# A change to a kernel

A Trainium2 kernel in Tile. Each change is traced through the code before it is run; then its result is given, and at the end why.

## The inputs

From the reference program:

~~~python
D_MODEL = 1024
BATCH = 1
SEQ = 512
DEPTH = 1
PLE_DIM = 256
N_ATT_HEADS = 8
ATT_HEAD_DIM = 64
ATT_WIDTH = N_ATT_HEADS * ATT_HEAD_DIM
KV_RANK = 128
N_IDX_HEADS = 8
IDX_HEAD_DIM = 64
TOPK_MAX = 256
Q_BLOCK = 128
D_CONV = 512
CONV_GROUPS = 8
CONV_K = 3
D_FF = 2816
FFN_CONV_K = 3
N_BRANCHES = 2
LN_EPS = 1e-5
DEEPNORM_ALPHA = (2.0 * DEPTH) ** 0.25
DEEPNORM_BETA = (8.0 * DEPTH) ** -0.25
IN_SPLITS = (ATT_WIDTH, KV_RANK, N_IDX_HEADS * IDX_HEAD_DIM, IDX_HEAD_DIM, N_IDX_HEADS,
             D_CONV, D_CONV, D_CONV, D_MODEL, D_MODEL)
IN_WIDTH = sum(IN_SPLITS)
kernel_name = "hybrid_dsa_shortconv_convffn_deepnorm_ple"
_drawn_inputs = setup_inputs
def setup_inputs(seed: int = 0) -> dict:
    key = jax.random.key(seed)
    ks = iter(jax.random.split(key, 40))
    f32 = jnp.float32
    def nrm(shape, scale):
        return jax.random.normal(next(ks), shape, f32) * scale
    def gain(shape):
        return 1.0 + 0.02 * jax.random.normal(next(ks), shape, f32)
    def bias(shape):
        return 0.02 * jax.random.normal(next(ks), shape, f32)
    L = DEPTH
    beta = DEEPNORM_BETA
    return {
        "x": jax.random.normal(next(ks), (BATCH, SEQ, D_MODEL), f32),
        "p": jax.random.normal(next(ks), (DEPTH, BATCH, SEQ, PLE_DIM), f32),
        "ln_emb_g": gain((D_MODEL,)),
        "ln_emb_b": bias((D_MODEL,)),
        "w_in": nrm((L, D_MODEL, IN_WIDTH), D_MODEL ** -0.5),
        "b_gate": bias((L, N_BRANCHES, D_MODEL)),
        "kv_norm_g": gain((L, KV_RANK)),
        "w_uk": nrm((L, N_ATT_HEADS, KV_RANK, ATT_HEAD_DIM), KV_RANK ** -0.5),
        "w_uv": nrm((L, N_ATT_HEADS, KV_RANK, ATT_HEAD_DIM), KV_RANK ** -0.5 * beta),
        "k_idx_ln_g": gain((L, IDX_HEAD_DIM)),
        "k_idx_ln_b": bias((L, IDX_HEAD_DIM)),
        "mix_conv_w": nrm((L, CONV_K, D_CONV), CONV_K ** -0.5),
        "mix_conv_b": bias((L, D_CONV)),
        "w_br_att": nrm((L, ATT_WIDTH, D_MODEL), ATT_WIDTH ** -0.5 * beta),
        "w_br_conv": nrm((L, D_CONV, D_MODEL), D_CONV ** -0.5 * beta),
        "w_o": nrm((L, D_MODEL, D_MODEL), D_MODEL ** -0.5 * beta),
        "ln1_g": gain((L, D_MODEL)),
        "ln1_b": bias((L, D_MODEL)),
        "w_ffn_up": nrm((L, D_MODEL, 2 * D_FF), D_MODEL ** -0.5),
        "ffn_conv_w": nrm((L, FFN_CONV_K, 2 * D_FF), FFN_CONV_K ** -0.5),
        "ffn_conv_b": bias((L, 2 * D_FF)),
        "w_ffn_down": nrm((L, D_FF, D_MODEL), D_FF ** -0.5 * beta),
        "w_ple_gate": nrm((L, D_MODEL, D_MODEL), D_MODEL ** -0.5),
        "b_ple_gate": bias((L, D_MODEL)),
        "w_ple": nrm((L, PLE_DIM, D_MODEL), PLE_DIM ** -0.5 * beta),
        "ln2_g": gain((L, D_MODEL)),
        "ln2_b": bias((L, D_MODEL)),
    }
def setup_inputs(seed=0):
    import zlib
    import numpy as np
    out = dict(_drawn_inputs(seed))
    spreads = {}
    factors = {'ln_emb_g': 2.675,
     'ln_emb_b': 2.842,
     'b_gate': 8.0,
     'kv_norm_g': 8.0,
     'w_uk': 3.701,
     'w_uv': 2.835,
     'k_idx_ln_g': 8.0,
     'k_idx_ln_b': 8.0,
     'mix_conv_b': 38.811,
     'w_br_att': 2.845,
     'ln1_g': 2.821,
     'ln1_b': 2.809,
     'ffn_conv_b': 7.129,
     'b_ple_gate': 64.0,
     'ln2_g': 7.835,
     'ln2_b': 7.848}
    for name, (base, spread) in spreads.items():
        noise = np.random.default_rng([zlib.crc32(name.encode()), seed]).standard_normal(out[name].shape)
        drawn = base * np.exp(spread * noise) if base else spread * noise
        out[name] = jnp.asarray(drawn.astype(out[name].dtype))
    for name, factor in factors.items():
        out[name] = (out[name] * factor).astype(out[name].dtype)
    return out
~~~

## The kernel

This version passes the check below. Parts that the changes do not touch are left out, as marked.

~~~python
from contextlib import ExitStack
import concourse.bass as bass
import concourse.tile as tile
from concourse import mybir
from concourse._compat import with_exitstack
from concourse.masks import make_identity
F32 = mybir.dt.float32
F32R = mybir.dt.float32r
AF = mybir.ActivationFunctionType
OP = mybir.AluOpType
P = 128
S = 512
D = 1024
NB = S // P
# ... lines 15 to 31 left out
class Chunk:
    def __init__(self, k, src, resident=False, lo="v", after=0, cols=1024, lead=None):
        self.k, self.src, self.resident, self.lo_eng, self.after = k, src, resident, lo, after
        self.cols = slice(*cols) if isinstance(cols, tuple) else slice(0, cols)
        self.lead = k.LEAD if lead is None else lead
# ... lines 37 to 39 left out
    def dma(self):
        self.raw = self.k.wpool.tile([P, 1024], F32, name=f"wr{self.n}", tag="wr", bufs=self.k.RAW)
        self.k.nc.sync.dma_start(self.raw[:, self.cols], self.src[:, self.cols])
    def split(self):
        k, nc = self.k, self.k.nc
        if self.resident:
            self.hi = k.k4(f"wh{self.n}", F32R)
            self.lo = k.k4(f"wl{self.n}", F32R)
        else:
            self.hi = k.wpool.tile([P, 1024], F32R, name=f"wh{self.n}", tag="wh", bufs=k.WHL)
            self.lo = k.wpool.tile([P, 1024], F32R, name=f"wl{self.n}", tag="wl", bufs=k.WHL)
        hi, lo, raw = (t[:, self.cols] for t in (self.hi, self.lo, self.raw))
        nc.scalar.copy(hi, raw)
        k.low(self.lo_eng, lo, raw, hi)
class Kern:
    RAW = 4
    WHL = 4
    LEAD = 3
    NK4 = 28
    SIDE_NS = 3600
    SUM_AT = 30
    ATT_AT = (-2, 0, 2, 4, 6, 7, 8, 10, 12, 13, 14)
    def __init__(self, ctx, tc, a, out):
        self.ctx, self.tc, self.nc, self.a, self.out = ctx, tc, tc.nc, a, out
        self._n = 0
        self.wpool = ctx.enter_context(tc.tile_pool(name="wpool", bufs=1))
# ... lines 66 to 71 left out
        self._n += 1
        return self._n
    def k4(self, name, dt=F32, shape=(P, 1024)):
        return self.main.tile(list(shape), dt, name=name, tag="k4", bufs=self.NK4)
# ... lines 76 to 82 stand in the diff
            t = self.ps("xT")
# ... lines 84 to 95 stand in the diff
        return self.psum.tile([P, 512], F32, name=f"{name}_{self.counter()}", tag="ps", bufs=8)
    def sm(self, name, shape, dt=F32, bufs=1):
        return self.small.tile(list(shape), dt, name=f"{name}_{self.counter()}", tag=name, bufs=bufs)
    def low(self, eng, lo, raw, hi):
        (self.nc.vector if eng == "v" else self.nc.gpsimd).tensor_tensor(lo, raw, hi.bitcast(F32), op=OP.subtract)
    def evac_split(self, hi, lo, src):
        self.nc.scalar.copy(hi, src)
        self.nc.vector.tensor_tensor(lo, src, hi.bitcast(F32), op=OP.subtract)
    def evac_split_by_pool(self, name, hi, lo, src):
        t = self.k2(name)
        self.nc.scalar.copy(t, src)
        self.nc.scalar.copy(hi, src)
        self.nc.gpsimd.tensor_tensor(lo, t, hi.bitcast(F32), op=OP.subtract)
# ... lines 109 to 113 left out
    def mm3_pair(self, heads, qs, n):
        for qp, kp in ((0, 0), (0, 1), (1, 0)):
            for o, q, k, half in heads:
                rows = slice(half * 64, half * 64 + 64)
                self.nc.tensor.matmul(o, q[rows, qp, qs], k[rows, kp, :n], start=qp + kp == 0, stop=qp == 1)
        return [x[0] for x in heads]
    def rstd(self, var):
        nc = self.nc
        v = self.sm("veps", [P, 1], bufs=4)
        nc.vector.tensor_scalar(v, var, EPS, None, op0=OP.add)
# ... lines 124 to 129 left out
    def ln_stats(self, z, st=None, halves=(0, 1)):
        nc = self.nc
        if st is None:
# ... lines 133 to 136 left out
    def ln_aggr(self, st):
# ... lines 138 to 142 left out
        nc.vector.tensor_scalar(nm, mv[:, 0:1], -1.0, None, op0=OP.mult)
        nmr = self.sm("nmr", [P, 1], bufs=4)
        nc.gpsimd.tensor_tensor(nmr, nm, r, op=OP.mult)
        return mv, r, nmr
# ... lines 147 to 153 left out
    def setup(self):
        nc, a = self.nc, self.a
        self.xb = [self.k4(f"x{b}") for b in range(NB)]
        self.pT = self.k4("pT", F32, (P, 2, S))
        self.wple = self.k4("wple", F32, (P, 2, 512))
        self.wx_raw = [self.k4(f"wxr{i}", F32, (P, 4, 200)) for i in range(2)]
# ... lines 160 to 168 left out
        for b in range(2, NB):
# ... lines 170 to 177 left out
        self.tri = self.k4("tri", F32, (P, S))
# ... lines 179 to 185 left out
        for b in range(1, NB):
            self.madd[b] = self.sm(f"madd{b}", [P, (b + 1) * P])
    def start(self):
# ... lines 189 to 229 left out
        def low(g, q):
            hi, lo = (self.hTt[q][:, :, i, 256 * g:256 * g + 256] for i in range(2))
            nc.vector.tensor_tensor(lo, hx[g, q], hi.bitcast(F32), op=OP.subtract)
        def ple(b):
            o = self.ps("ple")
            tb = slice(b * P, (b + 1) * P)
# ... lines 236 to 246 left out
        def small_proj(b, between=None):
            o = self.ps("ckv")[:, :400]
            tb = slice(b * P, (b + 1) * P)
# ... lines 250 to 262 left out
        def small_norm(bs):
# ... lines 264 to 281 left out
            def rest():
                for i, b in enumerate(bs):
# ... lines 284 to 287 left out
                    for k in range(2):
                        nc.vector.scalar_tensor_tensor(kn[:, k], kn[:, 2], r[:, 1, i:i + 1], self.kib,
                                                       op0=OP.mult, op1=OP.add)
                    cn = self.sm("cn", [P, R], bufs=4)
                    nc.vector.scalar_tensor_tensor(cn, o[:, :R], r[:, 0, i:i + 1], self.kvg, op0=OP.mult, op1=OP.mult)
                    nc.scalar.copy(self.ckn[:, 0, b], cn)
# ... lines 294 to 296 left out
        def small_T(b):
# ... lines 298 to 300 left out
            tb = slice(b * P, (b + 1) * P)
            nc.tensor.transpose(self.ck_ps[:, tb], cn, self.ident)
            nc.tensor.transpose(self.ki_ps[:, tb], kn[:, :2].rearrange("p a d -> p (a d)"), self.ident)
# ... lines 304 to 329 left out
        self.advance(0, 1)
# ... lines 331 to 337 left out
        self.advance(0, 2)
# ... lines 339 to 353 left out
        self.advance(0, 4)
# ... lines 355 to 358 left out
        self.advance(0, 5)
        rest()
        for b in range(NB):
# ... lines 362 to 364 left out
        def finish():
            self.ckT = self.k4("ckT", F32R, (P, 2, S))
            self.kiT = self.k4("kiT", F32R, (P, 2, S))
            for b in range(NB):
                small_T(b)
            self.evac_split(self.kiT[:, 0], self.kiT[:, 1], self.ki_ps)
            self.evac_split(self.ckT[:, 0], self.ckT[:, 1], self.ck_ps)
        self.small_keys = finish
    def fm(self, chunk, n=slice(0, S), nm="fm", o=None):
        o = self.ps(nm)[:, :n.stop - n.start] if o is None else o
        w = [t.rearrange("p (k m) -> p k m", k=KC) for t in (chunk.hi, chunk.lo)]
        for c in range(KC):
            self.mm3(o, w[0][:, c], w[1][:, c], self.hT[c][:, 0, n], self.hT[c][:, 1, n],
                     c == 0, c == KC - 1)
        return o
    def plan(self):
        nc, a = self.nc, self.a
# ... lines 382 to 387 stand in the diff
            self.chunks.append(c)
            return c
        def step(fn, ws=()):
            i = len(self.steps)
            for w in ws:
                if w.need is None:
                    w.need = i
                w.last = i
            self.steps.append(fn)
        def wa(i, **kw):
            return chunk(a["w_a"][i], **kw)
        self.qiT, self.qaT = [], []
        LATE = slice(P, S)
        def qidx(j, w):
            def f():
                o = self.fm(w, LATE, "qi")
                t = self.k4(f"qi{j}", F32R, (P, 2, S - P))
                self.evac_split(t[:, 0], t[:, 1], o)
                self.qiT.append(t)
            return f
        def qatt(j, w):
            def f():
                o = self.fm(w, nm="qa")
                t = self.k4(f"qa{j}", F32R, (P, 2, S))
                self.evac_split_by_pool(f"qac{j}", t[:, 0], t[:, 1], o)
                self.qaT.append(t)
            return f
        self.first_half = []
        def in_halves(fn, w):
            ab = [slice(0, 256), slice(256, S)]
# ... lines 418 to 423 left out
            self.first_half.append(first)
            return second
        self.score = {}
        def scores(b, heads):
            SB = (b + 1) * P
            if b not in self.score:
                self.score[b] = self.k4(f"score{b}", F32, (P, SB))
            sc = self.score[b]
            os = self.mm3_pair([(self.ps("raw")[:, :SB], self.qiT[h // 2], self.kiT, h % 2) for h in heads],
                               slice((b - 1) * P, b * P), SB)
            for h, o in zip(heads, os):
                rl = self.k2(f"rl{b}_{h}")[:, :SB]
                nc.scalar.activation(rl, o, AF.Relu, scale=SCALE)
                prev = self.tri[:, S - SB:] if h == 0 else sc
                nc.vector.scalar_tensor_tensor(sc, rl, self.widx[b][:, h:h + 1], prev,
                                               op0=OP.mult, op1=OP.add)
        def topk(b):
# ... lines 441 to 450 left out
            nc.vector.tensor_scalar(self.madd[b], cur, LIMIT, DROP, op0=OP.is_ge, op1=OP.mult)
            self.ready.add(b)
            yield SB
        def topks():
            for b in range(1, NB):
# ... lines 456 to 460 left out
        def uk_prep():
            raw = self.k2("wuk_raw")
            nc.scalar.dma_start(raw, a["w_uk"])
            self.wuk = self.k4("wuk", F32R, (P, 2, 512))
            nc.scalar.copy(self.wuk[:, 0], raw)
            nc.gpsimd.tensor_tensor(self.wuk[:, 1], raw, self.wuk[:, 0].bitcast(F32), op=OP.subtract)
        def kproj():
            for j in range(4):
                o = self.ps("kT")
                js = slice(j * P, (j + 1) * P)
                self.mm3(o, self.wuk[:, 0, js], self.wuk[:, 1, js], self.ckT[:, 0], self.ckT[:, 1], True, True)
                t = self.k4(f"kT{j}", F32R, (P, 2, S))
                self.evac_split(t[:, 0], t[:, 1], o)
                self.kT.append(t)
        self.olat = {}
        self.attT = []
        def att_a(g, b):
            SB = (b + 1) * P
            qs = slice(b * P, (b + 1) * P)
# ... lines 480 to 512 left out
        def att_c(g, b, pTs):
# ... lines 514 to 518 left out
            tb = slice(b * P, (b + 1) * P)
# ... lines 520 to 536 left out
            def f():
                if n - 3 in (3, 7):
                    att_d((n - 3) // 4)
                if 0 <= n - 2 < len(seq):
                    g, b = seq[n - 2]
                    att_c(g, b, self.att_state.pop(("b", n - 2)))
                if 0 <= n - 1 < len(seq):
                    g, b = seq[n - 1]
                    self.att_state["b", n - 1] = att_b(g, b, self.att_state.pop(("a", n - 1)))
                if 0 <= n < len(seq):
                    g, b = seq[n]
                    while b not in self.ready:
                        next(self.side)
                    self.att_state["a", n] = att_a(g, b)
# ... lines 551 to 560 left out
        def conv_mix(dst, src, j):
            v = self.vec
            w = [v[:, NV_MW + j + 4 * i:NV_MW + j + 4 * i + 1] for i in range(3)]
            nc.scalar.activation(dst, src, AF.Identity, bias=v[:, NV_MB + j:NV_MB + j + 1], scale=w[2])
            for i in (1, 0):
# ... lines 566 to 568 left out
                nc.gpsimd.tensor_tensor(dst[:, 2 - i:], dst[:, 2 - i:], t[:, :n], op=OP.add)
        def cvc(o, j):
            t = self.k2(f"cvc{j}")
            nc.scalar.copy(t, o)
            self.cv["c"] = t
        def cvx(o, j):
            u = self.k2(f"cvu{j}")
            nc.vector.tensor_tensor(u, o, self.cv["c"], op=OP.mult)
# ... lines 577 to 579 left out
        def cvb(o, j):
            y = self.k2(f"cvy{j}")
            nc.vector.tensor_tensor(y, o, self.cv["t"], op=OP.mult)
            d = self.k4(f"cvT{j}", F32R, (P, 2, S))
            nc.scalar.copy(d[:, 0], y)
            nc.gpsimd.tensor_tensor(d[:, 1], y, d[:, 0].bitcast(F32), op=OP.subtract)
            self.cvT.append(d)
        fns = dict(c=cvc, x=cvx, b=cvb)
        def conv(kind, j, w):
            def f():
                fns[kind](self.fm(w, nm="cv"), j)
# ... lines 591 to 593 left out
        def gate(j, which, w):
            def f():
                o = self.fm(w, nm="gt")
                if which == 0:
                    self.gs[j] = [None, o]
                    return
                pa, pc = self.gs[j][1], o
                if j < 2:
                    s = [self.k2(f"sig{j}{i}") for i in range(2)]
                else:
                    t = self.k4(f"sig{j}", F32, (P, 2, S))
                    s = [t[:, 0], t[:, 1]]
                for i, src in ((0, pa), (1, pc)):
                    col = NV_GATE + 8 * i + j
                    nc.scalar.activation(s[i], src, AF.Sigmoid, bias=self.vec[:, col:col + 1])
                self.gs[j] = s
            return f
        def branch(jj, which, w):
            src = (self.attT, self.cvT)[which]
            def f():
                wh, wl = (t.rearrange("p (j k m) -> p j k m", j=2, k=4) for t in (w.hi, w.lo))
                for i in range(2):
                    j = 2 * jj + i
                    s = self.gs[j]
                    o = self.ps("br")
                    for c in range(4):
                        self.mm3(o, wh[:, i, c], wl[:, i, c], src[c][:, 0], src[c][:, 1], c == 0, c == 3)
                    nc.vector.tensor_tensor(s[which], o, s[which], op=OP.mult)
                    if which == 0:
                        nc.vector.tensor_tensor(s[0], s[0], s[1], op=OP.add)
                        d = self.k4(f"mT{j}", F32R, (P, 2, S))
                        nc.scalar.copy(d[:, 0], s[0])
                        nc.gpsimd.tensor_tensor(d[:, 1], s[0], d[:, 0].bitcast(F32), op=OP.subtract)
                        self.mT.append(d)
                        del self.gs[j]
            return f
        def tok_mm(o, w, kk, act, b, start, stop, n=slice(0, 512)):
            tb = slice(b * P, (b + 1) * P)
            wh, wl = (t.rearrange("p (k n) -> p k n", k=2)[:, kk, n] for t in (w.hi, w.lo))
            nc.tensor.matmul(o, act[:, 0, tb], wh, start=start, stop=False)
            nc.tensor.matmul(o, act[:, 0, tb], wl, start=False, stop=False)
            nc.tensor.matmul(o, act[:, 1, tb], wh, start=False, stop=stop)
        def wb(i, **kw):
            return chunk(a["w_b"][i], **kw)
        def and_scores(j, fn):
            def f():
                fn()
                if j < 0:
                    self.small_keys()
                    return
                for b in (3, 2, 1):
                    scores(b, range(2 * j, 2 * j + 2))
            return f
        early = [(wa(8 + i, lo="pv"[i], resident=True), kind) for i, kind in enumerate("cx")]
        for w, kind in early:
            w.second = in_halves(lambda o, kind=kind: fns[kind](o, 0), w)
        for j in range(4):
            fn = qidx(j, w := wa(j))
            step(and_scores(j - 2, fn) if j else fn, [w])
        for i, (w, kind) in enumerate(early):
# ... lines 654 to 661 stand in the diff
            def f():
                fn()
                kproj()
            return f
        at_first = len(self.steps)
        order = [("b", 0)] + [("q", j) for j in range(4)] + [(kind, j) for j in range(1, 4) for kind in "cxb"]
        att_at = {len(order) + at: n for n, at in enumerate(self.ATT_AT)}
        order += [("g", 0, 0), ("g", 0, 1), ("g", 1, 0), ("g", 1, 1), ("r", 0, 1),
                  ("g", 2, 0), ("g", 2, 1), ("g", 3, 0), ("g", 3, 1), ("r", 1, 1), ("g", 4, 0), ("g", 4, 1),
                  ("g", 5, 0), ("g", 5, 1), ("r", 2, 1), ("r", 0, 0), ("r", 1, 0), ("r", 2, 0)]
# ... lines 672 to 681 stand in the diff
                fn = qatt(o[1], w)
            else:
                w = wa(8 + 3 * o[1] + "cxb".index(o[0]), lo="p")
                fn = conv(*o, w)
# ... lines 686 to 688 left out
            n = att_at.get(i)
            if n is not None:
                fn = with_att(n, fn)
            if n == 4:
                uv = chunk(a["w_uv"], resident=True)
                ws.append(uv)
            step(fn, ws)
# ... lines 696 to 702 stand in the diff
            self.bcast("ln_emb_g", D, ge)
            self.bcast("ln_emb_b", D, be)
            for t in (ge, be):
                nc.scalar.mul(t, t, ALPHA)
            for b in range(NB):
                t = self.k4(f"hr{b}")
                nc.sync.dma_start(t, self.hdram[b])
                nc.gpsimd.tensor_tensor(t, t, ge, op=OP.mult)
                nc.gpsimd.tensor_tensor(t, t, be, op=OP.add)
                self.hr.append(t)
        def ln1_load():
            self.g1, self.b1 = self.k4("g1"), self.k4("b1")
            self.bcast("ln1_g", D, self.g1)
            self.bcast("ln1_b", D, self.b1)
        self.preps.setdefault(at_first + max(att_at) + 2, []).append(res_load)
        self.acc = {}
        def wo_half0(kk, w):
            def f():
                if kk == 0:
                    ln1_load()
                    for b in range(NB):
                        self.acc[b] = self.ps("wo")
                for i in range(2):
                    for b in range(NB):
                        tok_mm(self.acc[b], w, i, self.mT[2 * kk + i], b, kk == 0 and i == 0, kk == 3 and i == 1)
                if kk == 3:
                    self.st1 = {}
                    for b in range(NB):
                        z = self.hr[b]
                        nc.vector.tensor_tensor(z[:, :512], self.acc[b], z[:, :512], op=OP.add)
                        self.st1[b] = self.ln_stats(z, halves=(0,))
            return f
        def ln1(b):
            z = self.hr[b]
            mv, r, nmr = self.ln_aggr(self.st1[b])
            nc.vector.scalar_tensor_tensor(z, z, mv[:, 0:1], self.g1, op0=OP.subtract, op1=OP.mult)
            nc.vector.scalar_tensor_tensor(z, z, r, self.b1, op0=OP.mult, op1=OP.add)
            self.h1.append(z)
# ... lines 741 to 747 stand in the diff
                for kk in range(4):
                    for i in range(2):
                        tok_mm(o, ws[kk], i, self.mT[2 * kk + i], b, kk == 0 and i == 0, kk == 3 and i == 1)
                z = self.hr[b]
                nc.vector.tensor_tensor(z[:, 512:], o, z[:, 512:], op=OP.add)
                self.ln_stats(z, self.st1[b], halves=(1,))
                ln1(b)
                if b >= 1:
                    ln1_T(b - 1)
            return f
        for kk in range(4):
            w = wb(kk)
            step(wo_half0(kk, w), [w])
        ws = [wb(4 + kk, resident=kk > 1, lo="p" if kk > 1 else "v") for kk in range(4)]
        for b in range(NB):
            step(wo_half1(b, ws), ws)
        def ple1(pc, w):
            def f():
                self.pw = [[self.k4(f"pw{h}{i}", F32, (P, 2, 512)) for i in range(2)] for h in range(2)]
                for i in range(2):
                    nc.sync.dma_start(self.pw[0][i], self.pwdram[i].rearrange("p (b n) -> p b n", b=2))
                act = [[t.rearrange("p (k t) -> p k t", k=2)[:, k] for t in (pc.hi, pc.lo)] for k in range(2)]
                for b in range(NB):
                    tb = slice(b * P, (b + 1) * P)
                    o = self.ps("ple")
                    for k in range(2):
                        wh, wl = (t.rearrange("p (k n) -> p k n", k=2)[:, k] for t in (w.hi, w.lo))
                        self.mm3(o, act[k][0][:, tb], act[k][1][:, tb], wh, wl, k == 0, k == 1)
                    nc.scalar.copy(self.pw[1][b // 2][:, b % 2], o)
            return f
        pc, w = chunk(a["p_T"]), wb(9)
        step(ple1(pc, w), [pc, w])
        at_ple = len(self.steps)
        def ple_gate(half, b, ws):
            def f():
                if half == 0 and b == 0:
                    self.bpg = self.k4("bpg")
                    self.bcast("b_ple_gate", D, self.bpg)
                o = self.ps("pg")
                for kk in range(4):
                    for i in range(2):
                        tok_mm(o, ws[kk], i, self.hT[2 * kk + i], b, kk == 0 and i == 0, kk == 3 and i == 1)
                rest = gated(half, b, o)
                if b == 0:
                    ln1_T(3)
                rest()
            return f
        def gated(half, b, o):
            hs = slice(half * 512, half * 512 + 512)
            s = self.k2(f"pg{half}{b}")
            nc.vector.tensor_tensor(s, o, self.bpg[:, hs], op=OP.add)
            nc.scalar.activation(s, s, AF.Sigmoid)
            pw = self.pw[half][b // 2][:, b % 2]
            nc.gpsimd.tensor_tensor(pw, s, pw, op=OP.mult)
            h = self.h1[b][:, hs]
            return lambda: nc.vector.scalar_tensor_tensor(h, h, ALPHA, pw, op0=OP.mult, op1=OP.add)
        def ple_gate1(kk, w):
            def f():
                if kk == 0:
                    self.acc = {b: self.ps("pg") for b in range(NB)}
                for b in range(NB):
                    for i in range(2):
                        tok_mm(self.acc[b], w, i, self.hT[2 * kk + i], b, kk == 0 and i == 0, kk == 3 and i == 1)
                if kk == 3:
                    for r in [gated(1, b, self.acc[b]) for b in range(NB)]:
                        r()
            return f
        ws = [wb(10 + kk, resident=True, lo="p") for kk in range(4)]
        for b in range(NB):
            step(ple_gate(0, b, ws), ws)
        for kk in range(4):
            w = wb(14 + kk)
            step(ple_gate1(kk, w), [w])
# ... lines 821 to 824 left out
        def slot(tiles, i, name, dt=F32):
            if i % 4 == 0:
                tiles.append(self.k4(f"{name}{i // 4}", dt, (P, 4, 256)))
            return tiles[i // 4][:, i % 4]
        def conv_up(j, which, o):
# ... lines 830 to 832 left out
            if which == 0:
                self.ff[j] = t
                self.later.append(lambda: nc.scalar.activation(t, t, AF.Silu))
            else:
                self.later.append(lambda: parts(j, self.ff.pop(j), t))
        def do_later():
# ... lines 839 to 841 left out
        def parts(j, g, t):
# ... lines 843 to 848 left out
            v.tensor_tensor(first, g[:, :256], t[:, :256], op=OP.mult)
            v.tensor_tensor(second, g[:, 256:], t[:, 256:], op=OP.mult)
            if late:
                v.tensor_tensor(p["T2"], p["T1"], second, op=OP.subtract)
                v.tensor_tensor(p["T3"], second, p["T3"], op=OP.subtract)
                nc.gpsimd.tensor_tensor(p["T4"], p["T2"], first, op=OP.add)
            else:
                hi, lo = (slot(x, i, n, F32R) for x, n in zip(self.split["B11"], ("B11h", "B11l")))
                nc.scalar.copy(hi, first)
                nc.gpsimd.tensor_tensor(p["T1"], second, first, op=OP.subtract)
                v.tensor_tensor(lo, first, hi.bitcast(F32), op=OP.subtract)
        def ffn(j, which, w):
            def f():
                o = self.fm(w, nm="ff")
                do_later()
# ... lines 864 to 870 stand in the diff
            g, u = a["w_a"][36 + 2 * j], a["w_a"][37 + 2 * j]
            def f():
                if i == 0:
                    nc.sync.dma_start(wsum[j][0][:, :512], u[:, :512])
                    nc.sync.dma_start(wsum[j][0][:, 512:], g[:, :512])
                else:
                    nc.sync.dma_start(wsum[j][1][:, :512], g[:, 512:])
                    nc.sync.dma_start(wsum[j][1][:, 512:], g[:, :512])
            return f
        def weight_add(j, i):
            u, (s0, s1) = a["w_a"][37 + 2 * j], wsum[j]
# ... lines 882 to 887 stand in the diff
                t, x, y, minus = ((b11, b11, b12, False), (b12, b22, b12, False),
                                  (b22, b11, b22, True), (b21, b22, b21, True))[n]
                if minus:
                    nc.vector.scalar_tensor_tensor(t, x, -1.0, y, op0=OP.mult, op1=OP.subtract)
                else:
                    nc.vector.tensor_tensor(t, x, y, op=OP.subtract)
            return f
        def row_parts(n):
            def f():
                b = self.hblock[((0, 0), (0, 1), (1, 1), (1, 0))[n]]
                hi, lo = (self.k4(f"hs{x}{n}", F32R, (P, 4, 256)) for x in "hl")
                nc.scalar.copy(hi, b)
                nc.vector.tensor_tensor(lo, b, hi.bitcast(F32), op=OP.subtract)
                self.hsum[n] = [(hi[:, c], lo[:, c]) for c in range(4)]
            return f
        self.hsum = {}
        def block_mm(o, w, at, rows, start, stop):
            wh, wl = (t.rearrange("p (k m) -> p k m", k=KC)[:, 4 * at:4 * at + 4] for t in (w.hi, w.lo))
# ... lines 906 to 910 left out
        def by_blocks(j, n, w):
            def rows(g, h):
                return [(self.hT[4 * g + c][:, 0, 256 * h:256 * h + 256], self.hT[4 * g + c][:, 1, 256 * h:256 * h + 256])
                        for c in range(4)]
            def f():
                if n == 0:
                    self.blocks[j] = [self.ps("ffb")[:, :256] for _ in range(3)] + [self.k2(f"c{i}{j}") for i in range(2)]
                x, y, z, cg, cu = self.blocks[j]
                A, B = slice(0, 256), slice(256, 512)
                if n == 0:
                    block_mm(x, w, 0, rows(0, 0), True, False)
                    nc.scalar.copy(cg[:, A], x)
                    block_mm(y, w, 1, rows(1, 0), True, True)
                    nc.vector.tensor_tensor(cg[:, A], cg[:, A], y, op=OP.add)
                elif n == 1:
                    block_mm(z, w, 0, self.hsum[0], True, False)
                    nc.scalar.mul(cu[:, B], z, -1.0)
                    block_mm(x, w, 1, self.hsum[2], False, False)
                    nc.scalar.copy(cg[:, B], x)
                    do_later()
                elif n == 2:
                    block_mm(z, w, 0, rows(1, 1), False, True)
                    nc.vector.tensor_tensor(cg[:, B], cg[:, B], z, op=OP.add)
                    block_mm(x, w, 1, self.hsum[1], False, False)
                    nc.vector.tensor_tensor(cu[:, B], cu[:, B], x, op=OP.subtract)
                    conv_up(j, 0, cg)
                else:
                    block_mm(x, w, 1, self.hsum[3], False, True)
                    nc.scalar.mul(cu[:, A], x, -1.0)
                    del self.blocks[j]
                    conv_up(j, 1, cu)
            return f
# ... lines 943 to 949 left out
                "abcd": lambda i: sd["acd"][i]}
        def sum_copy(n, i):
            return lambda: nc.sync.dma_start(sd[n][i], wd[base[n], i])
        def sum_add(n, i):
# ... lines 954 to 982 stand in the diff
        TAILC = 4
        PRODUCTS = ((wd[0], "B11", "X"), (wd[1], "B21", "Y"), (sd["acd"], "T2", "X"), (wd[3], "T4", "W"),
                    (sd["ac"], "T3", "X"), (sd["cd"], "T1", "Z"), (sd["abcd"], "B22", "V"))
        self.banks, self.mv2 = {}, {}
        F0, F1 = slice(0, 512), slice(512, 1024)
        def take_part(name, q):
            n = 4 if q < 2 else HALF - 8
            if name in ("B21", "T1"):
# ... lines 991 to 993 left out
                hi, lo = (t[:, 4 * q:4 * q + 4] for t in self.in_hT)
            else:
                hi, lo = (self.k4(f"{name}{x}{q}", F32R, (P, 4, 256)) for x in "hl")
            for t, ts in zip((hi, lo), self.split.setdefault(name, ([], []))):
                ts.append(t)
            raw = self.part[name][q]
            nc.scalar.copy(hi[:, :n], raw[:, :n])
            self.low("v", lo[:, :n], raw[:, :n], hi[:, :n])
        def load_last():
            self.st2 = {b: self.sm("st2", [P, 4, 6], bufs=4)[:, :4 if b == NB - 1 else 2] for b in range(NB)}
            self.g2, self.b2 = ([self.k2(f"{n}{h}") for h in range(2)] for n in ("g2", "b2"))
            for n, ts in (("ln2_g", self.g2), ("ln2_b", self.b2)):
# ... lines 1006 to 1011 left out
        def product_mm(o, c, n, kk, w, blk):
            name, bank = PRODUCTS[n][1:]
            hi, lo = self.split[name]
            wh, wl = (t.rearrange("p (k n) -> p k n", k=2) for t in (w.hi, w.lo))
            tb = slice(blk * P, blk * P + P)
            for i in range(min(2, HALF - 2 * kk)):
                k = 2 * kk + i
                ah, al = (t[k // 4][:, k % 4, tb] for t in (hi, lo))
# ... lines 1020 to 1023 left out
        def add_to(b, fs, o, op=OP.add):
            z = self.h1[b][:, fs]
            if op is OP.add:
                nc.vector.tensor_tensor(z, o, z, op=OP.add)
            else:
                nc.vector.tensor_tensor(z, z, o, op=op)
        def part_stats(b, fs):
            w = 256 if b == NB - 1 else 512
            for i in range(fs.start // w, fs.stop // w):
                nc.vector.bn_stats(self.st2[b][:, i], self.h1[b][:, i * w:i * w + w])
        def after_product(n):
            o = [x[0] for x in self.banks[PRODUCTS[n][2]]]
            for i in range(2):
                e, l = i, 2 + i
                if n in (0, 1):
                    add_to(e, F0, o[i])
                    if n == 1:
                        part_stats(e, F0)
                elif n == 2:
                    add_to(l, F0, o[i])
                elif n == 3:
                    add_to(e, F1, o[i])
                elif n == 4:
                    add_to(e, F1, o[i], OP.subtract)
                    part_stats(e, F1)
                    self.mv2[e] = mean_rstd(self.st2[e])
                    add_to(l, F1, o[i], OP.subtract)
        def finish_late(blk):
            o, b = self.banks["Z"][blk][0], 2 + blk
            add_to(b, F1, o)
            part_stats(b, F1)
            add_to(b, F0, o, OP.subtract)
        def product(n, kk, w):
            def f():
                if n == 0 and kk == 0:
                    load_last()
                bank = PRODUCTS[n][2]
                if kk == 0 and n not in (2, 4):
                    self.banks[bank] = [[self.ps("dn")[:, :c[1] - c[0]] for c in cuts(n, blk)] for blk in range(2)]
                for blk in range(2):
                    for o, c in zip(self.banks[bank][blk], cuts(n, blk)):
                        product_mm(o, slice(*c), n, kk, w, blk)
                if kk == NCH - 1 and n < 5:
                    after_product(n)
                if n == 5 and kk in (1, 3):
                    last_norm(kk // 2)
                if n == 6:
                    finish_late(kk)
            return f
        def mean_rstd(st):
            mv = self.sm("mv", [P, 2], bufs=4)
# ... lines 1075 to 1094 stand in the diff
                for q, (_, be) in qs:
                    nc.vector.scalar_tensor_tensor(z[:, q], z[:, q], r, be, op0=OP.mult, op1=OP.add)
                nc.sync.dma_start(rows[:, 512:], z[:, 512:])
                (nc.sync if b < 2 else nc.scalar).dma_start(rows[:, :512], z[:, :512])
            if b == NB - 2:
                self.pending.append(rest)
            else:
                rest()
        def tail(blk, ws):
            b = 2 + blk
            def f():
                for o, c in zip(self.banks["V"][blk], cuts(6, blk)):
                    for n, w in enumerate(ws):
                        product_mm(o, slice(*c), 6, NCH - TAILC + n, w, blk)
                    add_to(b, slice(*c), o)
                    part_stats(b, slice(*c))
                    if self.pending:
                        self.pending.pop()()
                last_norm(b)
            return f
        self.pending = []
        for i, (name, q) in enumerate((p[1], q) for p in PRODUCTS[1:] for q in range(3)):
            self.preps.setdefault(len(self.steps) + 8 * i // 5, []).append(lambda x=name, q=q: take_part(x, q))
        for n, (src, name, bank) in enumerate(PRODUCTS):
            for kk in range(NCH if n < 6 else NCH - TAILC):
                w = chunk(src[kk], cols=1024 if kk < NCH - 1 else 512)
                step(product(n, kk, w), [w])
        ws = [chunk(sd["abcd"][kk], resident=kk > 3, cols=1024 if kk < NCH - 1 else 512) for kk in range(NCH - TAILC, NCH)]
        for blk in range(2):
            step(tail(blk, ws), ws)
        self.preps.setdefault(5, []).append(uk_prep)
# ... lines 1126 to 1129 left out
    def advance(self, i, most=10 ** 9):
        ch = self.chunks
        def load():
            while self.nd < len(ch) and self.nd < self.ns + self.RAW:
                ch[self.nd].dma()
                self.nd += 1
        load()
        while self.ns < min(len(ch), most) and ch[self.ns].due <= i:
            c = ch[self.ns]
            if not c.resident and sum(not x.resident and x.last >= i for x in ch[:self.ns]) >= self.WHL:
                break
            c.split()
            self.ns += 1
# ... lines 1143 to 1149 stand in the diff
            if self.side_from is not None and i >= self.side_from:
                left = self.SIDE_NS
                while left > 0:
                    c = next(self.side, None)
                    if c is None:
                        self.side_from = None
                        break
                    left -= c
# ... lines 1158 to 1160 left out
def _layout(inputs):
# ... lines 1162 to 1172 left out
    wa = [col(q_idx, j) for j in range(4)] + [col(q_att, j) for j in range(4)]
    for j in range(4):
        wa += [col(cv_c, j), col(cv_x, j), col(cv_b, j)]
    for j in range(8):
        wa += [col(g_att, j), col(g_conv, j)]
    for j in range(NF):
        wa += [col(up[:, :DFF], j), col(up[:, DFF:], j)]
# ... lines 1180 to 1204 left out
    return {
        "x": g["x"][0], "p_T": rows(np.ascontiguousarray(g["p"][0, 0].T)).reshape(P, -1),
        "w_a": np.stack(wa), "w_b": np.stack(wb), "w_br": np.stack(br), "w_dn": down,
# ... lines 1208 to 1233 left out
~~~

## The check

Each version is built for the chip and then run in the instruction-level simulator with its race detector on. The run must end, and the outputs must be finite and agree with the reference within bounds. A version can fail by a data race, a semaphore race, a deadlock, NaN or inf, wrong values, a read of memory that it has not written, or a refusal by the build. The simulator fills memory that was never written with NaN and refuses most reads of bytes that still belong to an earlier tile. Tile gives a tile its slot at its first write; tiles of one tag take their slots in the order in which the code first writes them, while other ready work may be reordered; a deadlock over slots is found when the kernel is built.

## Change 1, to the kernel above

~~~diff
--- before.py
+++ after.py
@@ -76,7 +76,7 @@
     def new_hT(self, name):
         self.hTt = [self.main.tile([P, 4, 2, S], F32R, name=f"{name}{i}", tag="hT", bufs=2) for i in range(2)]
         self.hT = [self.hTt[c // 4][:, c % 4] for c in range(KC)]
-    def put_T(self, b, h, keep=None):
+    def put_T(self, b, h):
         nc = self.nc
         tb = slice(b * P, (b + 1) * P)
         for g in range(2):
@@ -84,12 +84,8 @@
             for i in range(4):
                 c = 4 * g + i
                 nc.tensor.transpose(t[:, i * P:(i + 1) * P], h[:, c * P:(c + 1) * P], self.ident)
-            t4 = t.rearrange("p (c t) -> p c t", c=4)
-            self.evac_split(self.hTt[g][:, :, 0, tb], self.hTt[g][:, :, 1, tb], t4)
-            if keep is not None:
-                if b % 2 == 0:
-                    keep[g, b // 2] = self.k4(f"hr{g}{b // 2}", F32, (P, 4, 256))
-                nc.scalar.copy(keep[g, b // 2][:, :, b % 2 * P:b % 2 * P + P], t4)
+            self.evac_split(self.hTt[g][:, :, 0, tb], self.hTt[g][:, :, 1, tb],
+                            t.rearrange("p (c t) -> p c t", c=4))
     def k2(self, name, dt=F32, shape=(P, 512)):
         return self.main.tile(list(shape), dt, name=name, tag="k2", bufs=8)
     def ps(self, name):
@@ -382,6 +378,7 @@
         self.steps = []
         self.chunks = []
         self.preps = {}
+        self.own_advance = set()
         self.nd = self.ns = 0
         def chunk(src, **kw):
             c = Chunk(self, src, **kw)
@@ -654,8 +651,11 @@
             step(and_scores(2 + i, w.second), [w])
             w.need = 0
         def with_att(n, fn):
+            i = len(self.steps)
+            self.own_advance.add(i)
             def f():
                 att_step(n)()
+                self.advance(i)
                 fn()
             return f
         def and_keys(fn):
@@ -672,10 +672,10 @@
         order += [("g", j, i) for j in (6, 7) for i in range(2)] + [("r", 3, 1), ("r", 3, 0)]
         for i, o in enumerate(order):
             if o[0] == "g":
-                w = wa(20 + 2 * o[1] + o[2], lo="p" if i <= max(att_at) else "v")
+                w = wa(20 + 2 * o[1] + o[2], lo="p" if i < 16 else "v")
                 fn = gate(o[1], o[2], w)
             elif o[0] == "r":
-                w = chunk(a["w_br"][2 * o[1] + o[2]], lo="p" if i <= max(att_at) else "v")
+                w = chunk(a["w_br"][2 * o[1] + o[2]], lo="p" if i < 16 else "v")
                 fn = branch(o[1], o[2], w)
             elif o[0] == "q":
                 w = wa(4 + o[1], lo="v" if o[1] == 1 else "p")
@@ -696,7 +696,6 @@
         uv.last = at_first + max(att_at)
         self.side_from = at_first - 1
         self.h1 = []
-        self.hblock = {}
         def res_load():
             self.hr = []
             ge, be = self.k4("ge"), self.k4("be")
@@ -741,7 +740,7 @@
         def ln1_T(b):
             if b == 0:
                 self.new_hT("h1T")
-            self.put_T(b, self.h1[b], self.hblock)
+            self.put_T(b, self.h1[b])
         def wo_half1(b, ws):
             def f():
                 o = self.ps("wo1")
@@ -864,7 +863,7 @@
                 conv_up(j, which, o)
             return f
         self.later = []
-        BY_BLOCKS = range(1, 14, 2)
+        BY_BLOCKS = [j for j in range(15) if j%3]
         wsum = {j: [self.dram.tile([P, 1024], F32, name=f"ws{i}{j}", tag=f"ws{i}{j}") for i in range(2)]
                 for j in BY_BLOCKS}
         def weight_copy(j, i):
@@ -882,6 +881,13 @@
             to, what = ((s0[:, :512], u[:, 512:]), (s0[:, 512:], s0[:, :512]),
                         (s1[:, :512], s0[:, 512:]), (s1[:, 512:], u[:, :512]))[i]
             return lambda: nc.gpsimd.dma_start(to, what, accum_op=OP.add, max_dma_last_dim=4096)
+        self.hblock = {}
+        def row_block(g, h):
+            def f():
+                t = self.hblock[g, h] = self.k4(f"hb{g}{h}", F32, (P, 4, 256))
+                hi, lo = (self.hTt[g][:, :, i, 256 * h:256 * h + 256].bitcast(F32) for i in range(2))
+                nc.vector.tensor_tensor(t, hi, lo, op=OP.add)
+            return f
         def row_sums(n):
             def f():
                 b11, b12, b21, b22 = (self.hblock[g, h] for g in range(2) for h in range(2))
@@ -954,29 +960,33 @@
             return lambda: nc.gpsimd.dma_start(sd[n][i], adds[n](i), accum_op=OP.add, max_dma_last_dim=4096)
         at_ff = len(self.steps)
         for n in range(4):
-            self.preps.setdefault(at_ff - 7 + n // 2, []).append(row_sums(n))
+            self.preps.setdefault(at_ff - 7 + n // 2, []).append(row_block(n // 2, n % 2))
+            self.preps.setdefault(at_ff - 5 + n // 2, []).append(row_sums(n))
             self.preps.setdefault(at_ff - 4 + n, []).append(row_parts((0, 2, 1, 3)[n]))
-        late_step, when = None, []
+        when, left = [], []
+        def last_block():
+            for j in left:
+                w = wa(37 + 2 * j, cols=(512, 1024))
+                step(by_blocks(j, 3, w), [w])
+            left.clear()
         for j in range(NF):
             if j in BY_BLOCKS:
                 ws = [wa(36 + 2 * j)] + [chunk(t) for t in wsum[j]]
                 for n, w in enumerate(ws):
                     step(by_blocks(j, n, w), [w])
-                late_step = j
+                    if n == 0:
+                        last_block()
+                left.append(j)
                 continue
             for which in (0, 1):
                 when.append(len(self.steps))
                 w = wa(36 + 2 * j + which)
                 step(ffn(j, which, w), [w])
-                if late_step is not None:
-                    w = wa(37 + 2 * late_step, cols=(512, 1024))
-                    step(by_blocks(late_step, 3, w), [w])
-                    late_step = None
-        self.preps.setdefault(len(self.steps), []).append(do_later)
+                last_block()
         for n, (j, i) in enumerate((j, i) for i in range(2) for j in BY_BLOCKS):
             self.preps.setdefault(at_first + n, []).append(weight_copy(j, i))
         for n, (j, i) in enumerate((j, i) for i in (0, 3, 1, 2) for j in BY_BLOCKS):
-            self.preps.setdefault(at_first + 8 + n, []).append(weight_add(j, i))
+            self.preps.setdefault(at_first + 8 + 3 * n // 4, []).append(weight_add(j, i))
         for n, (name, i) in enumerate(copies):
             self.preps.setdefault(at_first + self.SUM_AT + n, []).append(sum_copy(name, i))
             self.preps.setdefault(when[n], []).append(sum_add(name, i))
@@ -1075,20 +1085,18 @@
             nc.vector.bn_aggr(mv, st)
             return mv, self.rstd(mv[:, 1:2])
         def last_norm(b):
-            by_pool = (0, 0, 448, 0)[b]
+            by_pool = b == NB - 2
             z, st = self.h1[b], self.st2[b]
             rows = self.out[b * P:(b + 1) * P, :]
-            gb = [[t[q.start // 512][:, q.start % 512:][:, :q.stop - q.start] for t in (self.g2, self.b2)]
-                  for q in (slice(0, by_pool), F1, slice(by_pool, 512))]
+            gb = [[t[h] for t in (self.g2, self.b2)] for h in range(2)]
             if by_pool:
                 mv, r, nmr = self.ln_aggr(st)
-                q = slice(0, by_pool)
-                nc.scalar.activation(z[:, q], z[:, q], AF.Identity, bias=nmr, scale=r)
-                nc.gpsimd.tensor_tensor(z[:, q], z[:, q], gb[0][0], op=OP.mult)
-                nc.gpsimd.tensor_tensor(z[:, q], z[:, q], gb[0][1], op=OP.add)
+                nc.scalar.activation(z[:, F0], z[:, F0], AF.Identity, bias=nmr, scale=r)
+                nc.gpsimd.tensor_tensor(z[:, F0], z[:, F0], gb[0][0], op=OP.mult)
+                nc.gpsimd.tensor_tensor(z[:, F0], z[:, F0], gb[0][1], op=OP.add)
             else:
                 mv, r = self.mv2.pop(b) if b in self.mv2 else mean_rstd(st)
-            qs = list(zip([F1, slice(by_pool, 512)], gb[1:]))
+            qs = [(F1, gb[1])] + ([] if by_pool else [(F0, gb[0])])
             for q, (g, _) in qs:
                 nc.vector.scalar_tensor_tensor(z[:, q], z[:, q], mv[:, 0:1], g, op0=OP.subtract, op1=OP.mult)
             def rest():
@@ -1143,7 +1151,8 @@
             load()
     def run(self):
         for i, fn in enumerate(self.steps):
-            self.advance(i)
+            if i not in self.own_advance:
+                self.advance(i)
             for f in self.preps.get(i, ()):
                 f()
             fn()
~~~

### Trace

1. The hunks, in order.
   - `put_T` loses `keep`, so the four k4 tiles `hr{g}{b}` and their ScalarE copies from PSUM go.
   - `own_advance` is added. `with_att` calls `self.advance(i)` after `att_step(n)`, and `run` skips its own call for those steps.
   - The low-part engine choice becomes `i < 16`.
   - `hblock` moves, and `row_block` fills k4 tiles `hb{g}{h}` from `hTt`.
   - `BY_BLOCKS` grows from 7 to 10 values, with 20 DRAM tiles.
   - `row_sums` moves two steps later.
   - `late_step` becomes the list `left` with `last_block()`.
   - The prep `do_later` at `len(self.steps)` is removed.
   - `weight_add` is paced by `3 * n // 4`.
   - `last_norm` splits at 512 instead of 448.

2. Does `row_block` read filled bytes? The step list gives 4 `ple_gate` and 4 `ple_gate1` steps before `at_ff`. Lines 821 to 824 are left out, but no step is expected from them. So `at_ff - 7` is `at_ple + 1`. `ln1_T(3)` runs inside step `at_ple`, so all four 128-column blocks of `h1T` are written before the prep. Operands are [128,4,256] in SBUF on VectorE, bitcast to F32, like those in `low`. hi + lo restores the value up to the rounding of lo.

3. Are the in-place sums still ordered? Prep lists are:
   - -7: blocks (0,0),(0,1)
   - -6: blocks (1,0),(1,1)
   - -5: sums 0, 1
   - -4: part 0, sums 2, 3
   - -3: part 2
   - -2: part 1
   - -1: part 3

   Part 0 reads b11 after sum 0, and sum 2 only reads b11. Part 2 reads b22 after sum 2. Part 3 reads b21 after sum 3. The order is right. k4 near there holds h1 4, pw 4, bpg 1, resident weights 8, hb 4: 21 of 28. Later the 8 weight tiles are finished and 8 `hs` tiles replace them.

4. `own_advance`: `i = len(self.steps)` is taken just before `step(fn, ws)`, so the index matches. `fn()` reads its weights after `self.advance(i)`. `uv` is attached at n == 4, while `att_d` first runs at n == 6. If `att_d` is the reader of `uv` (its body is left out), the split of `uv` comes before it.

5. Weight sums with ten values: copies sit at `at_first + n`, n = 0..19, and adds at `at_first + 8 + 3n//4`, n = 0..39.
   - First: copy at 0, add at 8.
   - Last s0: copy at 9, add at 8+6 = 14.
   - s1: first copy at 10, add 3 (n = 10) at 15; last copy at 19, add (n = 19) at 22.
   - The last add, n = 39, is at 37.

   `order` has 38 entries and 17 steps follow, so `at_ff` is `at_first + 55`. No prefetch of a few chunks reaches back to 37. For the accumulating DMAs the Trainium skill's DMA page asks for a completion wait between accesses to the same bytes. These are tiles of `self.dram`, whose dependencies Tile tracks and turns into waits.

6. `when` now holds 2 × 12 = 24 entries, since NF = 22. `sd` has four names, and 11 halves give NCH = 6, so 24 copies are expected. Indices 0..23 fit exactly. The copies end at `at_first + 53`, before the first add at 55.

7. Chunk order around `last_block`: for j = 2 the list is c0 = wa(40), c1 = s0, c2 = s1, c3 = wa(39), while the use order is c0, c3, c1, c2. Let c3 be used at step i. At i-1, c0, c1, c2 are live: 3 < WHL = 4, so c3 is split. At i+2, c2, c4 and c5 are live and c1's slot is free. Slots come from a free pool, so no cycle is seen. Raw tiles are loaded and split in one order.

8. PSUM: x1 stays live while x2 and y2 are written, with z1 finished. That is at most four or five of 8 banks. Distinct tiles take distinct banks, so the `start` of x2 does not clear the bits of x1. k2 near j = 2, n = 1 holds cg2, cu2, two conv results and the temporaries of `parts`, at most about 8. The order of `parts` is 0, 1, 2, 3, ..., so `slot` appends at i % 4 == 0 correctly.

9. `last_norm(2)`: `gb[0]` covers F0 with 512-wide tiles and `gb[1]` covers F1. F0 goes to ScalarE and the Pool, F1 to VectorE. Shapes match.

10. Who flushes `self.later` now? Printed callers are `ffn` (after `fm`, before `conv_up`) and `by_blocks` at n == 1. The last feed-forward steps are j = 21, because 21 is not in `BY_BLOCKS`.
    - `ffn(21, 0)` runs `do_later()` and then queues the Silu.
    - `ffn(21, 1)` runs `do_later()`, then `conv_up(21, 1, o)` queues `parts(21, ...)`.

    No later `by_blocks` or `ffn` exists, since `left` is empty. The removed prep at `len(self.steps)` was the call that ran this entry. `product`, `after_product`, `finish_late`, `tail` and the printed lines of `take_part` and `load_last` contain no flush. Lines 1006 to 1011 and 1126 to 1129 are left out; the verdict does not assume a flush there.

11. Consequence: `parts(21)` handles late index 21 - 11 = 10, which is element 2 of the third tile (q = 2) of B21, B22 and the T tiles. `take_part` with q = 2 uses `n = HALF - 8` = 3 and executes `nc.scalar.copy(hi[:, :n], raw[:, :n])`, so it reads elements 0, 1 and 2. For B21 this prep is i = 2, at `len(self.steps) + 3`. Elements 0 and 1 come from j = 19 and 20. Element 2 has no writer. The slot has tag k4 and was used by earlier tiles, so its bytes are stale or NaN. This holds on every schedule, because the writer is never emitted.

12. Weighing: the row blocks, DRAM sums, chunk order, banks and final norm close. The dropped final `do_later` leaves the last 128 channels' late part unwritten, and `take_part("B21", 2)` meets it first. The forecast is a refused read of bytes that this tile never wrote. The remaining doubt is an unseen flush in the left-out lines.

Verdict before the run: it reads memory that it has not written, or goes out of bounds (chance of passing: 27 in 100).

### Result

The version read memory that it had not written, or went out of bounds.

~~~text
RuntimeError: Attempt to read data for sbuf tensor B212_6125 (id: 839) accessed memory that's potentially conflicting with
  - hsl1_3874 (line 75, id: 564)
~~~

## Trying a fix

Steps 10 and 11 found it: `B212_6125` is `B21`'s third tile, element 2 unwritten; `hsl1_3874`, from `row_parts(1)`, held that k4 slot, allocated at line 75. The repair must run `parts(21)` before every `take_part` and product: the removed prep's place does.

~~~diff
--- before.py
+++ after.py
@@ -984,4 +984,5 @@
                 step(ffn(j, which, w), [w])
                 last_block()
+        self.preps.setdefault(len(self.steps), []).append(do_later)
         for n, (j, i) in enumerate((j, i) for i in range(2) for j in BY_BLOCKS):
             self.preps.setdefault(at_first + n, []).append(weight_copy(j, i))
~~~

The prep is registered before the `take_part` preps of the same index and runs before `load_last`, so `parts(21)` fills element 2 of every third tile, B11's split included, before its readers. Index 10 opens no new slot tile, so the k4 count stays. The remaining risk is a second fault behind the stopped run, in the DRAM sums, the moved `advance` or the final norm; these held in the trace, so a pass is likely. Chance of passing: 88 in 100.

The patched version passed the check.

The pass confirms the missing flush; no chip ran the patched version. The patch cures the fault by emitting `parts(21)` again and gives up one deletion of the change. Two claims are too wide. By step 11 `parts(21)` is late, and B11's split and `p["T1"]` are written under `else:`: "every third tile, B11's split included" is false. "Before every `take_part` and product" is too: `take_part("B21", 2)` at `len(self.steps) + 3` is the first reader.

## Why change 1 failed

The rule comes from the message and the stated check: most reads of a tile are refused where the slot still holds an earlier tile's bytes. Work appended to `self.later` is emitted only if a `do_later` follows the last append. Before the change, the prep `do_later` at `len(self.steps)` protected these lines.

A chip would be harmed too, by the code: the missing instructions leave foreign values in the down projection (not run).

The trace in hindsight. The forecast before the run was right, and steps 10 and 11 decided it. The result settles the doubt about a flush in the left-out lines, and of "stale or NaN" in step 11 it shows stale. The patched version's pass bears out that nothing else in the change fails the check. Step 4 rested on the left-out body of `att_d`, step 7 on the left-out `due`, step 8 on the left-out lines of `parts`, and steps 6 and 11 on the left-out HALF and NCH.

To carry over. When a change rewrites a loop whose steps queue deferred work, find the flush that follows the last append, and check that it still precedes the first reader of what the last entry writes.
